# A change to a kernel

A Trainium2 kernel in Tile. Each change is traced through the code before it is run; then its result is given, and at the end why.

## The inputs

From the reference program:

~~~python
D_MODEL = 1024
BATCH = 1
SEQ = 2048
DEPTH = 1
D_MIX = 2 * D_MODEL
D_MLSTM = D_MIX // 2
NH_MLSTM = 8
DH_MLSTM = D_MLSTM // NH_MLSTM
MLSTM_CHUNK = 128
D_LRU = D_MIX - D_MLSTM
NB_LRU = 8
BS_LRU = D_LRU // NB_LRU
LRU_C = 8.0
CONV_W = 4
N_EXPERTS = 32
N_GROUPS = 8
EXPERTS_PER_GROUP = N_EXPERTS // N_GROUPS
TOP_K = 2
D_FF = D_MODEL // 2
MOE_BLOCK = 128
DEEPNORM_ALPHA = (2 * DEPTH) ** 0.25
DEEPNORM_BETA = (8 * DEPTH) ** -0.25
LN_EPS = 1e-5
N_IN = 4 * D_MLSTM + 2 * NH_MLSTM + 2 * D_LRU
IN_SPLITS = (2 * D_MLSTM, 3 * D_MLSTM, 4 * D_MLSTM, 4 * D_MLSTM + NH_MLSTM,
             4 * D_MLSTM + 2 * NH_MLSTM, 4 * D_MLSTM + 2 * NH_MLSTM + D_LRU)
kernel_name = "hymba_mlstm_rglru_deepnorm_grouped_moe"
~~~

The reference program's inputs, by name, type and shape:

~~~text
x: float32 [1, 2048, 1024]
c: float32 [1, 1024]
w_ada: float32 [1, 1024, 6144]
b_ada: float32 [1, 6144]
w_in: float32 [1, 1024, 6160]
b_in: float32 [1, 6160]
w_conv_m: float32 [1, 4, 2048]
b_conv_m: float32 [1, 2048]
mh_norm_g: float32 [1, 1024]
w_conv_r: float32 [1, 4, 1024]
b_conv_r: float32 [1, 1024]
w_a: float32 [1, 8, 128, 128]
b_a: float32 [1, 1024]
w_x: float32 [1, 8, 128, 128]
b_x: float32 [1, 1024]
lru_lambda: float32 [1, 1024]
lru_norm_g: float32 [1, 1024]
w_out: float32 [1, 2048, 1024]
w_router: float32 [1024, 32]
b_router: float32 [32]
w_gate: float32 [1, 32, 1024, 512]
w_up: float32 [1, 32, 1024, 512]
w_down: float32 [1, 32, 512, 1024]
ln_g: float32 [1, 2, 1024]
ln_b: float32 [1, 2, 1024]
~~~

## The kernel

This version passes the check below. Parts that the changes do not touch are left out, as marked.

~~~python
import math
import concourse.bass as bass
import concourse.tile as tile
from concourse import mybir
from concourse.masks import make_identity
F32 = mybir.dt.float32
F32R = mybir.dt.float32r
I32 = mybir.dt.int32
AF = mybir.ActivationFunctionType
ALU = mybir.AluOpType
PSUM = bass.MemoryType.PSUM
DRAM = bass.MemoryType.DRAM
P = 128
D = 1024
S = 2048
KD = D // P
NT = S // P
CH = 512
NCHUNK = S // CH
JC = CH // P
NH = 8
EPS = 1e-5
ALPHA = 2.0 ** 0.25
NE = 32
DFF = 512
BIG = 1e30
GC0 = math.sqrt(2.0 / math.pi)
GC1 = GC0 * 0.044715
# ... lines 29 to 34 stand in the diff
    mask = cn["mask"]
    tri = cn["tri"]
    ones = cn["ones"]
    expm = cn["mhalf"]
    tiny = cn["tiny"]
    w_in = A["w_in"][0]
    import contextlib
    es = contextlib.ExitStack()
    with es:
        kp = es.enter_context(tc.tile_pool(name="kp", bufs=1))
        sp = es.enter_context(tc.tile_pool(name="sp", bufs=4))
        xp = es.enter_context(tc.tile_pool(name="xp", bufs=4))
        ps = es.enter_context(tc.tile_pool(name="ps", bufs=1, space=PSUM))
        start = tc.tile_pool(name="start", bufs=1)
        stp = start.__enter__()
        def mm(*a, **k):
            tc.keep_in_program_order(nc.tensor.matmul(*a, **k))
        def tpose(o, i, idn=ident):
            tc.keep_in_program_order(nc.tensor.transpose(o, i, idn))
        def X(shape=(P, D)):
            return xp.tile(list(shape), F32, tag="x", name="x")
        def T(tag, bufs=1, shape=(P, CH), dt=F32):
            return tp.tile(list(shape), dt, tag=tag, name=tag, bufs=bufs)
        def pacc():
            return ps.tile([P, CH], F32, tag="acc", name="acc", bufs=3)
        def ptr():
            return ps.tile([P, CH], F32, tag="tr", name="tr", bufs=2)
        stA = stp.tile([P, P], F32, name="stA")
        nc.sync.dma_start(stA[96:104], A["c"].rearrange("o (k p) -> (o k) p", p=P))
        nc.sync.dma_start(stA[0:64], A["w_conv_m"][0].rearrange("k (n p) -> k n p", p=P))
        nc.sync.dma_start(stA[64:96], A["w_conv_r"][0].rearrange("k (n p) -> k n p", p=P))
        nc.sync.dma_start(stA[104:120], A["b_ada"][0, 0:2 * D].rearrange("(n p) -> n p", p=P))
        nc.sync.dma_start(stA[120:128], A["lru_lambda"][0].rearrange("(n p) -> n p", p=P))
        zt = {}
        def load_x(c):
            zt[c] = []
            for j in range(JC):
                x = X()
                r0 = c * CH + j * P
                nc.sync.dma_start(x, A["x"][0, r0:r0 + P, :])
                zt[c].append(x)
        def norm_x(c):
            for x in zt[c]:
# ... lines 78 to 80 left out
                mv = sp.tile([P, 2], F32, tag="mv", name="mv")
                nc.vector.bn_aggr(mv, st.rearrange("p a b -> p (a b)"))
                rs = sp.tile([P, 1], F32, tag="rs", name="rs")
                nc.vector.tensor_scalar(rs, mv[:, 1:2], EPS, None, ALU.add)
                nc.gpsimd.tensor_tensor(rs, rs, expm[:, 0:1], ALU.pow)
                nc.vector.tensor_scalar(x, x, mv[:, 0:1], rs, ALU.subtract, ALU.mult)
        load_x(0)
        wa_t = []
        for k in range(KD):
            wa = stp.tile([P, 2 * D], F32, tag="wa", name="wa", bufs=4)
            nc.sync.dma_start(wa, A["w_ada"][0, k * P:(k + 1) * P, 0:2 * D])
            wa_t.append(wa)
        stB = stp.tile([P, P], F32, name="stB")
        nc.gpsimd.memset(stB, 0.0)
        for lo, n, src in ((0, 32, A["b_in"][0, 0:4096]), (32, 16, A["b_in"][0, 4112:6160]),
                           (48, 16, A["b_conv_m"][0]), (64, 8, A["b_conv_r"][0]),
                           (72, 8, A["b_a"][0]), (80, 8, A["b_x"][0]),
                           (88, 8, A["mh_norm_g"][0]), (96, 8, A["lru_norm_g"][0])):
            nc.sync.dma_start(stB[lo:lo + n], src.rearrange("(n p) -> n p", p=P))
        colA = kp.tile([P, P], F32, name="colA")
        colB = kp.tile([P, P], F32, name="colB")
        for st, col in ((stA, colA), (stB, colB)):
            t = ptr()
            tpose(t[:, :P], st, ident)
# ... lines 105 to 135 left out
        nc.vector.tensor_scalar(cn["gcol"][:, 0:8], colB[:, 88:96], 0.5, None, ALU.mult)
        nc.vector.tensor_copy(cn["gcol"][:, 8:16], colB[:, 96:104])
# ... lines 138 to 169 left out
        for i in range(2):
            v_ = kp.tile([P, JC, 130], F32, name=f"vaug{i}")
            nc.gpsimd.memset(v_[:, :, 128:130], 1.0)
            vaug.append(v_)
        decb = kp.tile([P, 2, NH, JC], F32, name="decb")
        colsC = [kp.tile([P, JC, 24], F32, name=f"colsC{i}") for i in range(2)]
        gcar = kp.tile([NH, 1], F32, name="gcar")
        nc.gpsimd.memset(gcar, 0.0)
        bif = kp.tile([40, 1], F32, name="bif")
        nc.gpsimd.memset(bif, 0.0)
        stk = kp.tile([40, CH], F32, name="stk")
        nc.gpsimd.memset(stk, 0.0)
        wif = stp.tile([P, KD * 40], F32, name="wif").rearrange("p (k n) -> p k n", n=40)
# ... lines 183 to 185 left out
        nc.sync.dma_start(bif[0:8], A["b_in"][0, 4096:4104].rearrange("(h o) -> h o", o=1))
        nc.sync.dma_start(bif[32:40], A["b_in"][0, 4104:4112].rearrange("(h o) -> h o", o=1))
        ifh = kp.tile([P, KD, 40], F32R, name="ifh")
        ifl = kp.tile([P, KD, 40], F32R, name="ifl")
        nc.scalar.activation(ifh, wif, AF.Copy)
        nc.vector.tensor_sub(ifl, wif, ifh.bitcast(F32))
        start.__exit__(None, None, None)
        tp = es.enter_context(tc.tile_pool(name="tp", bufs=1))
        rp = es.enter_context(tc.tile_pool(name="rp", bufs=2))
        wp = es.enter_context(tc.tile_pool(name="wp", bufs=5))
        up = es.enter_context(tc.tile_pool(name="up", bufs=2))
        uT = {}
        def emit_uT(c):
            uh = up.tile([P, KD, CH], F32R, tag="uh", name="uh")
            ul = up.tile([P, KD, CH], F32R, tag="ul", name="ul")
            uT[c] = (uh, ul)
            return [lambda ks=ks: emit_uT_k(c, ks) for ks in ((0, 1), (2, 3), (4, 5), (6, 7))]
        def emit_uT_k(c, ks):
            uh, ul = uT[c]
            for k in ks:
                t = ptr()
                for j in range(JC):
                    tpose(t[:, j * P:(j + 1) * P], zt[c][j][:, k * P:(k + 1) * P])
                u = T("th" if k % 2 else "y", 1 if k % 2 else 2)
                nc.scalar.activation(uh[:, k, :], t, AF.Identity, scale=sc1[:, k:k + 1], bias=sh1[:, k:k + 1])
                nc.scalar.activation(u, t, AF.Identity, scale=sc1[:, k:k + 1], bias=sh1[:, k:k + 1])
                nc.vector.tensor_sub(ul[:, k, :], u, uh[:, k, :].bitcast(F32))
        seq = []
        for half in range(2):
            for h in range(NH):
                for base in (4112, 5136, 0, 1024, 2048, 3072):
                    seq.append(base + h * P)
        wq = {}
        wstate = {"next": 0, "free": 5}
        def load_w(most=99):
            while wstate["free"] > 0 and wstate["next"] < min(len(seq), most):
                i = wstate["next"]
                col = seq[i]
                raw = rp.tile([P, KD, P], F32, tag="raw", name="raw")
                nc.sync.dma_start(raw, w_in[:, col:col + P].rearrange("(k p) n -> p k n", p=P))
                wh = wp.tile([P, KD, P], F32R, tag="wh", name="wh")
                wl = wp.tile([P, KD, P], F32R, tag="wl", name="wl")
                nc.scalar.activation(wh, raw, AF.Copy)
                nc.vector.tensor_sub(wl, raw, wh.bitcast(F32))
                wq[i] = (wh, wl)
                wstate["next"] += 1
                wstate["free"] -= 1
        def proj(wh, wl, c, m=P):
            uh, ul = uT[c]
            p = pacc()
            n = 0
            for k in range(KD):
                for a, b in ((wh, ul), (wh, uh), (wl, uh)):
# ... lines 239 to 253 stand in the diff
            nc.scalar.activation(ift, p[0:40], AF.Identity, bias=bif)
            cc_ = colsC[c % 2]
            r = {}
            def g1():
                t = ptr()[:, :JC * 40].rearrange("p (j n) -> p j n", n=40)
                for j in range(JC):
                    tpose(t[:, j, :], ift[:, j * P:(j + 1) * P], ident[:40, :40])
                r["i"] = t[:, :, 0:8]
                f = sp.tile([P, JC, NH], F32, tag="gf", name="gf", bufs=1)
# ... lines 263 to 265 left out
                nc.vector.scalar_tensor_tensor(f, f, 0.0, z, ALU.min, ALU.subtract)
                r["lf"] = f
            def g2():
                pb = ptr()[:, 480:480 + JC * NH].rearrange("p (j n) -> p j n", n=NH)
                mm(pb, tri, r["lf"], start=True, stop=True)
# ... lines 271 to 275 left out
            def g3():
                t = ptr()
                for j in range(JC):
                    tpose(t[0:40, j * P:(j + 1) * P], r["ab"][:, j, :])
                a, b, g = T("l1", 1)[0:NH], T("l2", 1)[0:NH], T("l3", 1)[0:NH]
                nc.scalar.activation(a, t[0:8], AF.Copy)
                nc.scalar.activation(b, t[32:40], AF.Copy)
                mp = sp.tile([NH, JC], F32, tag="mp", name="mp")
                nc.vector.tensor_copy(mp[:, 0:1], gcar)
                for j in range(JC):
                    js = slice(j * P, (j + 1) * P)
                    e_ = (j + 1) * P
                    nc.vector.tensor_tensor_scan(g[:, js], ones[0:NH], a[:, js], mp[:, j:j + 1], ALU.mult, ALU.max)
                    nxt = mp[:, j + 1:j + 2] if j < JC - 1 else gcar
                    nc.vector.tensor_add(nxt, g[:, e_ - 1:e_], b[:, e_ - 1:e_])
                g3_ = g.rearrange("h (j t) -> h j t", t=P)
                nc.sync.dma_start(rows_dram[0, :, c * CH:(c + 1) * CH], g)
# ... lines 293 to 295 left out
                nc.sync.dma_start(rows_dram[1, :, c * CH:(c + 1) * CH], wi)
                dc = sp.tile([NH, JC], F32, tag="dc", name="dc")
                nc.vector.tensor_sub(dc, mp, g[:, P - 1:CH:P])
                nc.scalar.activation(dc, dc, AF.Exp)
                nc.sync.dma_start(dec_dram[c], dc)
                nc.sync.dma_start(decb[:, c % 2], dec_dram[c:c + 1].to_broadcast([P, NH, JC]))
# ... lines 302 to 305 left out
                nc.scalar.activation(stk[32:40], b, AF.Exp, scale=-1.0)
            def g4():
                t = ptr()[:, :JC * 40].rearrange("p (j n) -> p j n", n=40)
                for j in range(JC):
                    tpose(t[:, j, :], stk[:, j * P:(j + 1) * P], ident[:40, :40])
                nc.vector.tensor_copy(cc_[:, :, 8:16], t[:, :, 0:8])
                nc.vector.tensor_scalar(cc_[:, :, 16:24], t[:, :, 32:40], SQRT_DH, None, ALU.mult)
            at(1, g1)
            at(2, g2)
            at(3, g3)
            at(5, g4)
            end_slot()
        def conv(x, w0, w1, w2, w3, bias, tag):
            y = T(tag, 2)
            nc.gpsimd.tensor_scalar(y, x[:, 0:CH], w0, bias, ALU.mult, ALU.add)
            for s_, w in ((1, w1), (2, w2), (3, w3)):
                nc.vector.scalar_tensor_tensor(y, x[:, s_:s_ + CH], w, y, ALU.mult, ALU.add)
            return y
        def evac_halo(p, hi, bias, tag):
# ... lines 325 to 329 left out
        def head(h, c, W):
# ... lines 331 to 338 left out
            for nm in ("q", "k"):
# ... lines 340 to 345 left out
                th = T("th", 1)
# ... lines 347 to 403 left out
            def p3():
                for pr in range(JC // 2):
# ... lines 406 to 413 left out
                    mv = sp.tile([P, 2, 2], F32, tag="mv2", name="mv2")
# ... lines 415 to 441 left out
        def lru(b, c, W):
# ... lines 443 to 455 left out
            g2 = T("l4", 1)
# ... lines 457 to 494 left out
            def q3():
# ... lines 496 to 499 left out
                nc.scalar.activation(y, t2, AF.Copy)
                nc.sync.dma_start(y_dram[8 + b, :, c * CH:(c + 1) * CH], y)
            at(1, q1)
            at(4, q2)
            at(6, q3)
            end_slot()
        def ada_part(i):
            acc = X()
            for k in range(KD):
                wa = X()
                nc.sync.dma_start(wa, A["w_ada"][0, k * P:(k + 1) * P, (2 + i) * D:(3 + i) * D])
                if k == 0:
                    nc.vector.tensor_scalar(acc, wa, cc[:, 0:1], None, ALU.mult)
                else:
                    nc.vector.scalar_tensor_tensor(acc, wa, cc[:, k:k + 1], acc, ALU.mult, ALU.add)
            row = X()[0:1]
            nc.sync.dma_start(row, A["b_ada"][:, (2 + i) * D:(3 + i) * D])
            for q in range(2):
                p = pacc()
                mm(p[0:1], ones[:, 0:1], acc[:, q * CH:(q + 1) * CH], start=True, stop=True)
                nc.vector.tensor_add(row[:, q * CH:(q + 1) * CH], row[:, q * CH:(q + 1) * CH], p[0:1])
            if i == 2:
                nc.vector.tensor_scalar(row, row, 1.0, None, ALU.add)
            nc.sync.dma_start(mods_dram[i:i + 1], row)
# ... lines 524 to 530 left out
        def take(names, last):
            W = {}
            for nm in names:
# ... lines 534 to 539 left out
                W[nm] = (*wq.pop(i), done)
            return W
        def unit(f, idx, cs, names):
            last = [False]
            W = take(names, last)
            for n, c in enumerate(cs):
                last[0] = (n == len(cs) - 1)
                yield
                f(idx, c, W)
        for half in range(2):
            cs = (2 * half, 2 * half + 1)
            if half == 0:
                for q, f in enumerate(emit_uT(1)):
                    at(min(q, 2), f)
            gates(cs[0])
            for n in range(NH):
                for k, _ in enumerate(unit(lru, n, cs, ("x", "g"))):
                    if n == 0 and k == 0 and half == 1:
                        for q, f in enumerate(emit_uT(3)):
                            at(min(q // 2, 1), f)
                    if n == 0 and k == 1:
                        gates(cs[1])
                for k, _ in enumerate(unit(head, n, cs, ("q", "k", "v", "o"))):
                    if half == 0 and n == NH - 1 and k == 1:
                        for q, f in enumerate(emit_uT(2)):
                            at(q, f)
                if half == 0 and n < 4:
                    ada_part(n)
                if half == 0 and n == NH - 2:
                    load_x(2)
                    norm_x(2)
# ... lines 571 to 598 stand in the diff
        nc.gpsimd.iota(it32, pattern=[[1, NE]], base=0, channel_multiplier=0, allow_small_or_imprecise_dtypes=True)
        it8b = kp.tile([P, 8], F32, name="it8b")
        it32b = kp.tile([P, NE], F32, name="it32b")
        nc.vector.tensor_scalar(it8b, it8, 64.0, None, ALU.add)
# ... lines 603 to 682 stand in the diff
                for k in range(4):
# ... lines 684 to 695 stand in the diff
            nc.vector.tensor_add(sel, aff, brow)
            v = sel.rearrange("p (g b) -> p g b", b=2)
            hi = sp.tile([P, 16], F32, tag="hi", name="hi")
            lo = sp.tile([P, 16], F32, tag="lo", name="lo")
            nc.vector.tensor_max(hi, v[:, :, 0], v[:, :, 1])
            nc.vector.tensor_tensor(lo, v[:, :, 0], v[:, :, 1], ALU.min)
            h2 = hi.rearrange("p (g a) -> p g a", a=2)
            l2 = lo.rearrange("p (g a) -> p g a", a=2)
            gs = sp.tile([P, 8], F32, tag="gs", name="gs")
            g2 = sp.tile([P, 8], F32, tag="g2", name="g2")
            g3 = sp.tile([P, 8], F32, tag="g3", name="g3")
            nc.vector.tensor_max(gs, h2[:, :, 0], h2[:, :, 1])
            nc.vector.tensor_tensor(g2, h2[:, :, 0], h2[:, :, 1], ALU.min)
            nc.vector.tensor_max(g3, l2[:, :, 0], l2[:, :, 1])
            nc.vector.tensor_max(g2, g2, g3)
            nc.vector.tensor_add(gs, gs, g2)
            def first(vals, n, it, itb, tag):
                m = sp.tile([P, 1], F32, tag="m" + tag, name="m" + tag)
                nc.vector.tensor_reduce(m, vals, mybir.AxisListType.X, ALU.max)
                c = sp.tile([P, n], F32, tag="c" + tag, name="c" + tag)
                nc.vector.tensor_scalar(c, vals, m, -64.0, ALU.is_ge, ALU.mult)
                nc.vector.tensor_add(c, c, itb)
                nc.vector.tensor_reduce(m, c, mybir.AxisListType.X, ALU.min)
                nc.vector.tensor_scalar(c, it, m, None, ALU.is_equal)
                return c, m
            og, _ = first(gs, 8, it8, it8b, "g")
            nc.vector.tensor_scalar(og, og, 1.0, BIG, ALU.subtract, ALU.mult)
            nc.vector.tensor_add(sel.rearrange("p (g e) -> p g e", e=4), sel.rearrange("p (g e) -> p g e", e=4),
                                 bc(og[:, :, None], [P, 8, 4]))
# ... lines 725 to 731 stand in the diff
                nc.vector.tensor_reduce(gt[:, j:j + 1], tmp, mybir.AxisListType.X, ALU.add)
# ... lines 733 to 775 stand in the diff
        ps = es.enter_context(tc.tile_pool(name="ps3", bufs=2, space=PSUM))
        def mm(*a, **k):
            tc.keep_in_program_order(nc.tensor.matmul(*a, **k))
        def tpose(o, i, idn=ident):
            tc.keep_in_program_order(nc.tensor.transpose(o, i, idn))
# ... lines 781 to 787 stand in the diff
            while nload[0] < min(upto, 12 * NE):
                e, i = divmod(nload[0], 12)
                t = rp.tile([P, D], F32, tag="raw", name="raw")
                if i < 8:
                    k = i // 2
                    src = A["w_up" if i % 2 else "w_gate"][0, e, 256 * k:256 * (k + 1), :]
                    nc.sync.dma_start(t.rearrange("p (k f) -> p k f", f=DFF), src.rearrange("(k p) f -> p k f", p=P))
                else:
                    nc.sync.dma_start(t, A["w_down"][0, e, P * (i - 8):P * (i - 7), :])
                raws[nload[0]] = t
                nload[0] += 1
        def split(e, a, b):
            hs = []
            for i in range(12 * e + a, 12 * e + b):
                load(i + 1)
                t = raws.pop(i)
                h = wp.tile([P, D], F32R, tag="wh", name="wh")
                lo = wp.tile([P, D], F32R, tag="wl", name="wl")
                nc.scalar.activation(h, t, AF.Copy)
                nc.vector.tensor_sub(lo, t, h.bitcast(F32))
# ... lines 808 to 824 stand in the diff
                pt = ps.tile([P, CH], F32, tag="tr", name="tr", bufs=2)
                for k in range(4):
                    kk = 4 * q + k
                    tpose(pt[:, k * P:(k + 1) * P], xg[:, kk * P:(kk + 1) * P])
# ... lines 829 to 837 stand in the diff
                if ks[0] == 0:
                    pg[half] = [ps.tile([P, CH], F32, tag="gu", name="gu", bufs=4)[:, 0:256] for _ in range(2)]
                for k in ks:
                    fs = slice((k % 2) * DFF + 256 * half, (k % 2) * DFF + 256 * half + 256)
                    ws = w[2 * (k // 2):2 * (k // 2) + 2]
                    for pp, (wh, wl) in zip(pg[half], ws):
                        mm(pp, xl[:, k, :], wh[:, fs], start=(k == 0), stop=False)
                    for pp, (wh, wl) in zip(pg[half], ws):
                        mm(pp, xh[:, k, :], wl[:, fs], start=False, stop=False)
# ... lines 847 to 855 stand in the diff
                pt = ps.tile([P, CH], F32, tag="tr", name="tr", bufs=2)[:, 0:256]
                for k in range(2):
                    tpose(pt[:, k * P:(k + 1) * P], hd[:, k * P:(k + 1) * P])
                hh = tp.tile([P, 256], F32R, tag="hh", name="hh", bufs=2)
                hl = tp.tile([P, 256], F32R, tag="hl", name="hl", bufs=2)
                nc.scalar.activation(hh, pt, AF.Copy)
                nc.vector.tensor_sub(hl, pt, hh.bitcast(F32))
                for k in range(2):
                    hT[2 * half + k] = (hh[:, k * P:(k + 1) * P], hl[:, k * P:(k + 1) * P])
            def down(k):
                dh, dl = w[8 + k]
                hh, hl = hT[k]
                for n in range(2):
                    ns = slice(n * CH, (n + 1) * CH)
                    mm(pd[n], hl, dh[:, ns], start=(k == 0), stop=False)
                    mm(pd[n], hh, dl[:, ns], start=False, stop=False)
                    mm(pd[n], hh, dh[:, ns], start=False, stop=(k == 3))
            gu(0, range(0, 8))
            hd = silu(0)
            gu(1, range(0, 6))
            hid_t(hd, 0)
            gu(1, range(6, 8))
            hd = silu(1)
            pd = [ps.tile([P, CH], F32, tag="pd", name="pd", bufs=2) for _ in range(2)]
            down(0)
            down(1)
            hid_t(hd, 1)
# ... lines 883 to 894 stand in the diff
        w = split(0, 0, LOOK)
        for e in range(NE):
# ... lines 897 to 943 stand in the diff
            mv = sp.tile([P, 2], F32, tag="mv", name="mv")
            nc.vector.bn_aggr(mv, st.rearrange("p a b -> p (a b)"))
# ... lines 946 to 957 stand in the diff
        cp = es.enter_context(tc.tile_pool(name="cp", bufs=1))
        dp = es.enter_context(tc.tile_pool(name="dp", bufs=1, space=DRAM))
        cn = consts(tc, cp)
        y_dram = dp.tile([16, P, S], F32, name="y_dram")
# ... lines 962 to 975 stand in the diff
    ident = cp.tile([P, P], F32, name="ident")
    make_identity(nc, ident)
    ones = cp.tile([P, P], F32, name="ones")
    nc.gpsimd.memset(ones, 1.0)
    mask = cp.tile([P, P], F32, name="mask")
    nc.gpsimd.memset(mask, 0.0)
    nc.gpsimd.affine_select(mask, mask, pattern=[[1, P]], compare_op=ALU.is_ge, fill=BIG, base=0,
                            channel_multiplier=-1)
    tri = cp.tile([P, P], F32, name="tri")
    nc.gpsimd.affine_select(tri, ones, pattern=[[1, P]], compare_op=ALU.is_ge, fill=0.0, base=0,
                            channel_multiplier=-1)
    cn["tri"] = tri
    mhalf = cp.tile([P, 8], F32, name="mhalf")
    nc.gpsimd.memset(mhalf, -0.5)
# ... lines 990 to 996 stand in the diff
_INS = ["x", "c", "w_ada", "b_ada", "w_in", "b_in", "w_conv_m", "b_conv_m", "mh_norm_g", "w_conv_r", "b_conv_r",
        "w_a", "b_a", "w_x", "b_x", "lru_lambda", "lru_norm_g", "w_out", "w_router", "b_router",
        "w_gate", "w_up", "w_down", "ln_g", "ln_b"]
def kernel(**inputs):
    import numpy as np
    import concourse.bacc as bacc
    from concourse.bass_utils import run_bass_kernel_spmd
    nc = bacc.Bacc("TRN2", target_bir_lowering=False, num_devices=1)
    arrays, A = {}, {}
    for name in _INS:
        a = np.ascontiguousarray(inputs[name])
        arrays[f"in_{name}_dram"] = a
        A[name] = nc.dram_tensor(f"in_{name}_dram", a.shape, mybir.dt.from_np(a.dtype), kind="ExternalInput").ap()
    out = nc.dram_tensor("out_0_dram", (1, S, D), F32, kind="ExternalOutput").ap()
    with tile.TileContext(nc) as tc:
        program(tc, A, out)
    r = run_bass_kernel_spmd(nc, [arrays], core_ids=[0])
    return r.results[0]["out_0_dram"]
~~~

## The check

Each version is built for the chip and then run in the instruction-level simulator with its race detector on. The run must end, and the outputs must be finite and agree with the reference within bounds. A version can fail by a data race, a semaphore race, a deadlock, NaN or inf, wrong values, a read of memory that it has not written, or a refusal by the build. The simulator fills memory that was never written with NaN and refuses most reads of bytes that still belong to an earlier tile. Tile gives a tile its slot at its first write; tiles of one tag take their slots in the order in which the code first writes them, while other ready work may be reordered; a deadlock over slots is found when the kernel is built. The race detector takes semaphore waits and drains, with what follows from them, as order. Queue order serves between TensorE's matmuls and transposes, except in the row-tile case below; on another engine it does not order a compute instruction's write after an earlier compute instruction's read, whatever the distance. It also counts as data races, when nothing orders them, two engines on one PSUM bank and 32-partition quadrant, reads included; two matmuls from different row tiles of one tiling mode into one bank and quadrant; and two Pool instructions in which different Q7 cores both read or both write the same 16 partitions, the cores being counted from each operand's start partition. A wait on an engine's compute instruction covers its earlier compute instructions. Most reads of SBUF or PSUM bytes last written under another tensor's name are refused, padding included.

## Change 1, to the kernel above

~~~diff
--- before.py
+++ after.py
@@ -29,6 +29,20 @@
 SQRT_DH = math.sqrt(128.0)
 def bc(ap, shape):
     return ap.to_broadcast(shape)
+class Slots:
+    def __init__(self):
+        self.n = 0
+        self.pieces = {}
+    def at(self, d, f):
+        self.pieces.setdefault(self.n + d, []).append(f)
+    def end(self):
+        n = self.n
+        self.n += 1
+        for f in self.pieces.pop(n, []):
+            f()
+    def drain(self):
+        while self.pieces:
+            self.end()
 def mixer_phase(tc, A, cn, y_dram, rows_dram, dec_dram, mods_dram):
     nc = tc.nc
     ident = cn["ident"]
@@ -239,15 +253,8 @@
                     mm(p[:m], a[:, k, :], b[:, k, :], start=(n == 0), stop=(n == 3 * KD - 1))
                     n += 1
             return p
-        slot = [0]
-        pieces = {}
-        def at(d, f):
-            pieces.setdefault(slot[0] + d, []).append(f)
-        def end_slot():
-            n = slot[0]
-            slot[0] += 1
-            for f in pieces.pop(n, []):
-                f()
+        slots = Slots()
+        at, end_slot = slots.at, slots.end
         def gates(c):
             p = proj(ifh, ifl, c, 40)
             ift = T("l1", 1)[0:40]
@@ -571,28 +578,64 @@
             if half == 0:
                 load_x(3)
                 norm_x(3)
-        while pieces:
-            end_slot()
-def out_phase(tc, A, cn, y_dram, mods_dram, x1_dram, u2_dram, list_dram):
+        slots.drain()
+def out_phase(tc, A, cn, y_dram, mods_dram, z_dram, u2_dram, list_dram):
     nc = tc.nc
-    ident, ones, tri, expm, gcol, gates = (cn[k] for k in ("ident", "ones", "tri", "mhalf", "gcol", "gates"))
+    ident, ones, tri, expm, gcol = (cn[k] for k in ("ident", "ones", "tri", "mhalf", "gcol"))
     from contextlib import ExitStack
     with ExitStack() as es:
-        wop = es.enter_context(tc.tile_pool(name="wop", bufs=1))
-        rp = es.enter_context(tc.tile_pool(name="rp2", bufs=2))
         kp = es.enter_context(tc.tile_pool(name="kp2", bufs=1))
         tp = es.enter_context(tc.tile_pool(name="tp2", bufs=2))
         sp = es.enter_context(tc.tile_pool(name="sp2", bufs=2))
+        rp = es.enter_context(tc.tile_pool(name="rp2", bufs=2))
+        wop = es.enter_context(tc.tile_pool(name="wop", bufs=1))
         ps = es.enter_context(tc.tile_pool(name="ps2", bufs=2, space=PSUM))
+        slots = Slots()
         def mm(*a, **k):
             tc.keep_in_program_order(nc.tensor.matmul(*a, **k))
         def tpose(o, i, idn=ident):
             tc.keep_in_program_order(nc.tensor.transpose(o, i, idn))
-        fill = tp.tile([P, D], F32, tag="u2", name="fill").bitcast(I32)[:, 0:512]
-        nc.gpsimd.iota(fill, pattern=[[0, 4], [1, P]], base=2 * S, channel_multiplier=0)
-        nc.sync.dma_start(list_dram.rearrange("(p f) o -> p (f o)", f=512), fill)
-        ids = kp.tile([P, 2, NT], I32, name="ids")
-        nc.gpsimd.iota(ids, pattern=[[S, 2], [P, NT]], base=0, channel_multiplier=1)
+        woh = [None] * 16
+        wol = [None] * 16
+        for m in range(16):
+            woh[m] = wop.tile([P, D], F32R, name=f"woh{m}")
+            wol[m] = wop.tile([P, D], F32R, name=f"wol{m}")
+        order = list(range(15, -1, -1))
+        def load_wo(m, i):
+            tag = "x" if i % 2 else "u2"
+            raw = tp.tile([P, D], F32, tag=tag, name=tag, bufs=2)
+            nc.sync.dma_start(raw, A["w_out"][0, m * P:(m + 1) * P, :])
+            nc.scalar.activation(woh[m], raw, AF.Copy, scale=gcol[:, m:m + 1])
+            nc.vector.scalar_tensor_tensor(wol[m], raw, gcol[:, m:m + 1], woh[m].bitcast(F32),
+                                           ALU.mult, ALU.subtract)
+        ysp = {}
+        def load_y(t):
+            hs = {}
+            for q in (1, 0):
+                raw = rp.tile([P, 8, P], F32, tag="yr", name="yr", bufs=2)
+                nc.sync.dma_start(raw, y_dram[8 * q:8 * q + 8, :, t * P:(t + 1) * P].rearrange("k p t -> p k t"))
+                h = rp.tile([P, 8, P], F32R, tag="yh", name="yh", bufs=3)
+                lo = rp.tile([P, 8, P], F32R, tag="yl", name="yl", bufs=3)
+                nc.scalar.activation(h, raw, AF.Copy)
+                nc.vector.tensor_sub(lo, raw, h.bitcast(F32))
+                hs[q] = (h, lo)
+            ysp[t] = hs
+        for i, m in enumerate(order[:2]):
+            load_wo(m, i)
+        load_y(0)
+        for i, m in enumerate(order[2:]):
+            load_wo(m, i)
+        rowt = {}
+        for nm, src in (("g1", mods_dram[0:1]), ("sh2", mods_dram[1:2]), ("sc2", mods_dram[2:3]),
+                        ("lg", A["ln_g"][0, 0:1]), ("lb", A["ln_b"][0, 0:1])):
+            rowt[nm] = kp.tile([P, D], F32, name="row_" + nm)
+            nc.sync.dma_start(rowt[nm], src.to_broadcast([P, D]))
+        for nm in ("lg", "lb"):
+            nc.gpsimd.tensor_scalar(rowt[nm], rowt[nm], ALPHA, None, ALU.mult)
+        wr = kp.tile([P, KD, NE], F32, name="wr")
+        brow = kp.tile([P, NE], F32, name="brow")
+        nc.sync.dma_start(wr, A["w_router"].rearrange("(k p) n -> p k n", p=P))
+        nc.sync.dma_start(brow, A["b_router"].rearrange("(o n) -> o n", o=1).to_broadcast([P, NE]))
         it8 = kp.tile([P, 8], F32, name="it8")
         it32 = kp.tile([P, NE], F32, name="it32")
         nc.gpsimd.iota(it8, pattern=[[1, 8]], base=0, channel_multiplier=0, allow_small_or_imprecise_dtypes=True)
@@ -603,80 +646,58 @@
         nc.vector.tensor_scalar(it32b, it32, 64.0, None, ALU.add)
         macc = kp.tile([P, NE], F32, name="macc")
         nc.gpsimd.memset(macc, 0.0)
-        wr = kp.tile([P, KD, NE], F32, name="wr")
-        brow = kp.tile([P, NE], F32, name="brow")
-        woh, wol = [], []
-        for m in range(16):
-            tag = "x" if m % 2 else "u2"
-            raw = tp.tile([P, D], F32, tag=tag, name=tag, bufs=2)
-            nc.sync.dma_start(raw, A["w_out"][0, m * P:(m + 1) * P, :])
-            h = wop.tile([P, D], F32R, name=f"woh{m}")
-            lo = wop.tile([P, D], F32R, name=f"wol{m}")
-            nc.scalar.activation(h, raw, AF.Copy, scale=gcol[:, m:m + 1])
-            nc.vector.scalar_tensor_tensor(lo, raw, gcol[:, m:m + 1], h.bitcast(F32), ALU.mult, ALU.subtract)
-            woh.append(h)
-            wol.append(lo)
-        rowt = {}
-        for nm, src in (("g1", mods_dram[0:1]), ("sh2", mods_dram[1:2]), ("sc2", mods_dram[2:3]),
-                        ("lg", A["ln_g"][0, 0:1]), ("lb", A["ln_b"][0, 0:1])):
-            rowt[nm] = kp.tile([P, D], F32, name="row_" + nm)
-            nc.sync.dma_start(rowt[nm], src.to_broadcast([P, D]))
-        nc.sync.dma_start(wr, A["w_router"].rearrange("(k p) n -> p k n", p=P))
-        nc.sync.dma_start(brow, A["b_router"].rearrange("(o n) -> o n", o=1).to_broadcast([P, NE]))
-        ysp = {}
-        def load_y(t):
-            hs = []
-            for q in range(2):
-                raw = rp.tile([P, 8, P], F32, tag="yr", name="yr", bufs=2)
-                nc.sync.dma_start(raw, y_dram[8 * q:8 * q + 8, :, t * P:(t + 1) * P].rearrange("k p t -> p k t"))
-                h = rp.tile([P, 8, P], F32R, tag="yh", name="yh", bufs=3)
-                lo = rp.tile([P, 8, P], F32R, tag="yl", name="yl", bufs=3)
-                nc.scalar.activation(h, raw, AF.Copy)
-                nc.vector.tensor_sub(lo, raw, h.bitcast(F32))
-                hs.append((h, lo))
-            ysp[t] = hs
-        def stats(x):
+        src = kp.tile([P, NT, 2, 2], I32, name="src")
+        nc.gpsimd.iota(src[:, :, :, 0], pattern=[[P, NT], [2 * S, 2]], base=0, channel_multiplier=1)
+        srcf = src.bitcast(F32)
+        def rstd(mv, eps):
+            rs = sp.tile([P, 1], F32, tag="rs", name="rs")
+            nc.vector.tensor_scalar(rs, mv[:, 1:2], eps, None, ALU.add)
+            nc.gpsimd.tensor_tensor(rs, rs, expm[:, 0:1], ALU.pow)
+            return rs
+        def stats(x, eps):
             st = sp.tile([P, 2, 6], F32, tag="st", name="st")
             for i in range(2):
                 nc.vector.bn_stats(st[:, i, :], x[:, i * 512:(i + 1) * 512])
             mv = sp.tile([P, 2], F32, tag="mv", name="mv")
             nc.vector.bn_aggr(mv, st.rearrange("p a b -> p (a b)"))
-            rs = sp.tile([P, 1], F32, tag="rs", name="rs")
-            nc.vector.tensor_scalar(rs, mv[:, 1:2], EPS, None, ALU.add)
-            nc.gpsimd.tensor_tensor(rs, rs, expm[:, 0:1], ALU.pow)
-            return mv, rs
+            return mv, rstd(mv, eps)
         def project(t):
             x = tp.tile([P, D], F32, tag="x", name="x", bufs=2)
             nc.sync.dma_start(x, A["x"][0, t * P:(t + 1) * P, :])
             po = [ps.tile([P, CH], F32, tag=f"po{n}", name=f"po{n}", bufs=2) for n in range(2)]
             hs = ysp.pop(t)
-            for m in range(16):
+            for i, m in enumerate(order):
                 h, lo = hs[m // 8]
                 k = m % 8
                 for n in range(2):
                     ns = slice(n * CH, (n + 1) * CH)
-                    mm(po[n], lo[:, k, :], woh[m][:, ns], start=(m == 0), stop=False)
+                    mm(po[n], lo[:, k, :], woh[m][:, ns], start=(i == 0), stop=False)
                 for n in range(2):
                     ns = slice(n * CH, (n + 1) * CH)
                     mm(po[n], h[:, k, :], wol[m][:, ns], start=False, stop=False)
-                    mm(po[n], h[:, k, :], woh[m][:, ns], start=False, stop=(m == 15))
+                    mm(po[n], h[:, k, :], woh[m][:, ns], start=False, stop=(i == 15))
+                if i in (3, 7, 11):
+                    slots.end()
             u = tp.tile([P, D], F32, tag="u2", name="u2", bufs=2)
             for n in range(2):
                 ns = slice(n * CH, (n + 1) * CH)
                 nc.vector.tensor_mul(u[:, ns], po[n], rowt["g1"][:, ns])
                 nc.vector.scalar_tensor_tensor(x[:, ns], x[:, ns], ALPHA, u[:, ns], ALU.mult, ALU.add)
-            mv, rs = stats(x)
-            nc.vector.tensor_scalar(x, x, mv[:, 0:1], rs, ALU.subtract, ALU.mult)
-            nc.vector.tensor_mul(x, x, rowt["lg"])
-            nc.gpsimd.tensor_add(x, x, rowt["lb"])
-            nc.sync.dma_start(x1_dram[t * P:(t + 1) * P, :], x)
-            mv, rs = stats(x)
-            nc.vector.tensor_scalar(u, x, mv[:, 0:1], rs, ALU.subtract, ALU.mult)
-            nc.vector.tensor_mul(u, u, rowt["sc2"])
-            nc.gpsimd.tensor_add(u, u, rowt["sh2"])
+            mv, rs = stats(x, EPS)
+            nc.vector.scalar_tensor_tensor(x, x, mv[:, 0:1], rowt["lg"], ALU.subtract, ALU.mult)
+            nc.vector.scalar_tensor_tensor(x, x, rs, rowt["lb"], ALU.mult, ALU.add)
+            nc.sync.dma_start(z_dram[t * P:(t + 1) * P, :], x)
+            mv, rs = stats(x, EPS * ALPHA * ALPHA)
+            nc.vector.scalar_tensor_tensor(u, x, mv[:, 0:1], rowt["sc2"], ALU.subtract, ALU.mult)
+            nc.vector.scalar_tensor_tensor(u, u, rs, rowt["sh2"], ALU.mult, ALU.add)
             nc.sync.dma_start(u2_dram[t * P:(t + 1) * P, :], u)
-            return u
-        def route(t, u):
+            r = {}
+            slots.at(3, lambda: route1(t, u, r))
+            slots.at(4, lambda: route2(t, r))
+            slots.at(5, lambda: route3(t, r))
+            slots.at(7, lambda: route4(t, r))
+            slots.end()
+        def route1(t, u, r):
             uT = tp.tile([P, KD, P], F32, tag="u2T", name="u2T", bufs=1)
             for q in range(2):
                 pt = ps.tile([P, CH], F32, tag="tr", name="tr", bufs=2)
@@ -684,12 +705,17 @@
                     kk = 4 * q + k
                     tpose(pt[:, k * P:(k + 1) * P], u[:, kk * P:(kk + 1) * P])
                 nc.scalar.activation(uT[:, 4 * q:4 * q + 4, :], pt.rearrange("p (k t) -> p k t", t=P), AF.Copy)
+            r["uT"] = uT
+        def route2(t, r):
             pr = ps.tile([P, CH], F32, tag="rt", name="rt", bufs=2)
             for k in range(KD):
-                mm(pr[0:NE, 0:P], wr[:, k, :], uT[:, k, :], start=(k == 0), stop=(k == KD - 1))
+                mm(pr[0:NE, 0:P], wr[:, k, :], r["uT"][:, k, :], start=(k == 0), stop=(k == KD - 1))
             aT = sp.tile([NE, P], F32, tag="aT", name="aT")
             nc.scalar.activation(aT, pr[0:NE, 0:P], AF.Sigmoid)
-            tpose(pr[:, P:P + NE], aT, ident[:NE, :NE])
+            r["pr"], r["aT"] = pr, aT
+        def route3(t, r):
+            pr = r["pr"]
+            tpose(pr[:, P:P + NE], r["aT"], ident[:NE, :NE])
             aff = sp.tile([P, NE], F32, tag="aff", name="aff")
             nc.vector.tensor_copy(aff, pr[:, P:P + NE])
             sel = sp.tile([P, NE], F32, tag="sel", name="sel")
@@ -725,7 +751,10 @@
             o1, i1 = first(sel, NE, it32, it32b, "1")
             nc.vector.scalar_tensor_tensor(sel, o1, -3.0 * BIG, sel, ALU.mult, ALU.add)
             o2, i2 = first(sel, NE, it32, it32b, "2")
-            gt = gates[:, t, :]
+            M = sp.tile([P, NE], F32, tag="M", name="M")
+            nc.vector.tensor_add(M, o1, o2)
+            r["M"], r["o"] = M, ((o1, i1), (o2, i2))
+            gt = sp.tile([P, 2], F32, tag="gt", name="gt")
             tmp = sp.tile([P, NE], F32, tag="tmp", name="tmp")
             for j, o in ((0, o1), (1, o2)):
                 nc.vector.tensor_mul(tmp, aff, o)
@@ -733,43 +762,45 @@
             den = sp.tile([P, 1], F32, tag="den", name="den")
             nc.vector.tensor_add(den, gt[:, 0:1], gt[:, 1:2])
             nc.vector.reciprocal(den, den)
-            nc.vector.tensor_scalar(gt, gt, den, None, ALU.mult)
-            M = sp.tile([P, NE], F32, tag="M", name="M")
-            nc.vector.tensor_add(M, o1, o2)
-            rk = pr[:, 192:192 + NE]
-            mm(rk, tri, M, start=True, stop=False)
+            nc.vector.tensor_scalar(srcf[:, t, :, 1], gt, den, None, ALU.mult)
+        def route4(t, r):
+            rk = r["pr"][:, 192:192 + NE]
+            mm(rk, tri, r["M"], start=True, stop=False)
             mm(rk, ones, macc, start=False, stop=True)
-            for j, (o, i) in enumerate(((o1, i1), (o2, i2))):
+            for j, (o, i) in enumerate(r["o"]):
+                tmp = sp.tile([P, NE], F32, tag="tmp", name="tmp")
                 nc.vector.tensor_mul(tmp, rk, o)
-                r = sp.tile([P, 1], F32, tag="r", name="r")
-                nc.vector.tensor_reduce(r, tmp, mybir.AxisListType.X, ALU.add)
-                nc.vector.tensor_scalar(r, r, 1.0, None, ALU.subtract)
-                nc.vector.scalar_tensor_tensor(r, i, float(S), r, ALU.mult, ALU.add)
+                q = sp.tile([P, 1], F32, tag="r", name="r")
+                nc.vector.tensor_reduce(q, tmp, mybir.AxisListType.X, ALU.add)
+                nc.vector.tensor_scalar(q, q, 1.0, None, ALU.subtract)
                 ri = sp.tile([P, 1], I32, tag="ri", name="ri", bufs=4)
-                nc.vector.tensor_copy(ri, r)
+                nc.vector.scalar_tensor_tensor(ri, i, float(S), q, ALU.mult, ALU.add)
                 nc.gpsimd.indirect_dma_start(
                     out=list_dram, out_offset=bass.IndirectOffsetOnAxis(ap=ri[:, :1], axis=0),
-                    in_=ids[:, j, t:t + 1], in_offset=None)
-            nc.vector.tensor_add(macc, macc, M)
-        load_y(0)
-        pend = None
+                    in_=src[:, t, j, :], in_offset=None)
+            nc.vector.tensor_add(macc, macc, r["M"])
+        fill = tp.tile([P, D], F32, tag="u2T", name="fill", bufs=1).bitcast(I32)
+        nc.gpsimd.memset(fill, 0)
+        nc.gpsimd.iota(fill.rearrange("p (q f c) -> p q f c", q=4, c=2)[:, :, :, 0], pattern=[[0, 4], [1, P]],
+                       base=S, channel_multiplier=0)
+        nc.sync.dma_start(list_dram.rearrange("(p f) c -> p (f c)", p=P), fill)
+        zero = tp.tile([P, D], F32, tag="u2T", name="zero", bufs=1)
+        nc.gpsimd.memset(zero, 0.0)
+        nc.sync.dma_start(z_dram[S:S + P, :], zero)
         for t in range(NT):
             if t + 1 < NT:
                 load_y(t + 1)
-            u = project(t)
-            if pend is not None:
-                route(*pend)
-            pend = (t, u)
-        route(*pend)
+            project(t)
+        slots.drain()
         pc = ps.tile([P, CH], F32, tag="rt", name="rt", bufs=2)
         mm(pc[:, 0:NE], ones, macc, start=True, stop=True)
         nc.vector.tensor_copy(cn["cnt"], pc[:, 0:NE])
-def moe_phase(tc, A, cn, u2_dram, list_dram, y2_dram, nstat=4):
+def moe_phase(tc, A, cn, u2_dram, list_dram, z_dram, mods_dram, nstat=4):
     nc = tc.nc
     ident, cnt = cn["ident"], cn["cnt"]
     from contextlib import ExitStack
     with ExitStack() as es:
-        rp = es.enter_context(tc.tile_pool(name="rp3", bufs=7))
+        rp = es.enter_context(tc.tile_pool(name="rp3", bufs=6))
         wp = es.enter_context(tc.tile_pool(name="wp3", bufs=16))
         tp = es.enter_context(tc.tile_pool(name="tp3", bufs=2))
         sp = es.enter_context(tc.tile_pool(name="sp3", bufs=4))
@@ -781,7 +812,7 @@
         nblk = sp.tile([P, NE], I32, name="nblk", bufs=1)
         nc.vector.tensor_scalar(nblk, cnt, P - 1, None, ALU.add)
         nc.vector.tensor_scalar(nblk, nblk, 7, None, ALU.arith_shift_right)
-        RAW = 7
+        RAW = 6
         raws = {}
         nload = [0]
         def load(upto):
@@ -808,17 +839,20 @@
                 hs.append((h, lo))
                 load(i + 1 + RAW)
             return hs
+        g2row = tp.tile([P, D], F32, name="g2row", bufs=1)
+        nc.sync.dma_start(g2row, mods_dram[3:4].to_broadcast([P, D]))
         def fetch(off, v=""):
-            idx = sp.tile([P, 1], I32, tag="idx" + v, name="idx", bufs=4)
+            idx = sp.tile([P, 2], I32, tag="idx" + v, name="idx", bufs=3)
             nc.sync.dma_start(idx, list_dram[bass.ds(off, P), :])
-            tok = sp.tile([P, 1], I32, tag="tok" + v, name="tok", bufs=4)
-            nc.vector.tensor_scalar(tok, idx, S - 1, None, ALU.bitwise_and)
-            xg = tp.tile([P, D], F32, tag="xg" + v, name="xg", bufs=1)
+            rows = sp.tile([P, 2], I32, tag="rows" + v, name="rows", bufs=3)
+            nc.vector.tensor_scalar(rows[:, 0:1], idx[:, 0:1], S - 1, None, ALU.bitwise_and)
+            nc.vector.tensor_scalar(rows[:, 1:2], idx[:, 0:1], 2 * S - 1, None, ALU.bitwise_and)
+            xg = tp.tile([P, D], F32, tag="xg" + v, name="xg", bufs=2 if v else 1)
             nc.gpsimd.indirect_dma_start(out=xg, out_offset=None, in_=u2_dram,
-                                         in_offset=bass.IndirectOffsetOnAxis(ap=tok[:, :1], axis=0))
-            return idx, xg, v
+                                         in_offset=bass.IndirectOffsetOnAxis(ap=rows[:, :1], axis=0))
+            return (idx, rows), xg, v
         def turn(f):
-            idx, xg, v = f
+            ir, xg, v = f
             xh = tp.tile([P, KD, P], F32R, tag="xh" + v, name="xh", bufs=1 if v else 2)
             xl = tp.tile([P, KD, P], F32R, tag="xl" + v, name="xl", bufs=1 if v else 2)
             for q in range(2):
@@ -829,9 +863,9 @@
                 p3 = pt.rearrange("p (k t) -> p k t", t=P)
                 nc.scalar.activation(xh[:, 4 * q:4 * q + 4, :], p3, AF.Copy)
                 nc.vector.tensor_sub(xl[:, 4 * q:4 * q + 4, :], p3, xh[:, 4 * q:4 * q + 4, :].bitcast(F32))
-            return idx, xh, xl
+            return ir, xh, xl, v
         def block(w, f, filler=None):
-            idx, xh, xl = f
+            (idx, rows), xh, xl, v = f
             hT = {}
             pg = {}
             def gu(half, ks):
@@ -847,9 +881,8 @@
                         mm(pp, xh[:, k, :], wh[:, fs], start=False, stop=(k == KD - 1))
             def silu(half):
                 g, u = pg[half]
-                th = tp.tile([P, 256], F32, tag="th", name="th", bufs=2)
-                nc.scalar.activation(th, g, AF.Tanh, scale=0.5)
-                nc.vector.scalar_tensor_tensor(th, th, 1.0, g, ALU.add, ALU.mult)
+                th = tp.tile([P, 256], F32, tag="th", name="th", bufs=1)
+                nc.scalar.activation(th, g, AF.Silu)
                 nc.vector.tensor_mul(th, th, u)
                 return th
             def hid_t(hd, half):
@@ -883,12 +916,16 @@
             nxt = filler() if filler else None
             down(2)
             down(3)
-            yo = tp.tile([P, D], F32, tag="yo", name="yo", bufs=2)
+            yo = tp.tile([P, D], F32, tag="yo" + v, name="yo", bufs=1)
             for n in range(2):
-                nc.scalar.activation(yo[:, n * CH:(n + 1) * CH], pd[n], AF.Copy, scale=0.5)
-            nc.gpsimd.indirect_dma_start(out=y2_dram, out_offset=bass.IndirectOffsetOnAxis(ap=idx[:, :1], axis=0),
-                                         in_=yo, in_offset=None)
-            return nxt
+                ns = slice(n * CH, (n + 1) * CH)
+                nc.vector.scalar_tensor_tensor(yo[:, ns], pd[n], idx.bitcast(F32)[:, 1:2], g2row[:, ns],
+                                               ALU.mult, ALU.mult)
+            return nxt, (yo, rows)
+        def store(o):
+            yo, rows = o
+            nc.gpsimd.indirect_dma_start(out=z_dram, out_offset=bass.IndirectOffsetOnAxis(ap=rows[:, 1:2], axis=0),
+                                         in_=yo, in_offset=None, compute_op=ALU.add)
         LOOK = 4
         load(RAW)
         cur = turn(fetch(0))
@@ -897,47 +934,47 @@
             w += split(e, LOOK, 12)
             if e + 1 < NE:
                 f = fetch((e + 1) * S)
-                nxt = block(w, cur, lambda: turn(f))
+                nxt, o = block(w, cur, lambda: turn(f))
                 wn = split(e + 1, 0, LOOK)
             else:
-                block(w, cur)
+                _, o = block(w, cur)
                 nxt = wn = None
             n = nc.values_load(cnt[0:1, e:e + 1], min_val=0, max_val=S)
-            def more(b):
-                with tc.If(n > b * P):
-                    if b < nstat:
-                        block(w, turn(fetch(e * S + b * P, "i")))
-                        more(b + 1)
+            def more(b, f):
+                t = turn(f)
+                if b + 1 < nstat:
+                    nf = fetch(e * S + (b + 1) * P, "i")
+                store(block(w, t)[1])
+                with tc.If(n > (b + 1) * P):
+                    if b + 1 < nstat:
+                        more(b + 1, nf)
                     else:
                         nb = nc.values_load(nblk[0:1, e:e + 1], min_val=0, max_val=S // P)
                         with tc.For_i(nstat, nb, 1) as i:
-                            block(w, turn(fetch(i * P + e * S, "i")))
-            more(1)
+                            store(block(w, turn(fetch(i * P + e * S, "i")))[1])
+            with tc.If(n > P) as cmp:
+                f = fetch(e * S + P, "i")
+                store(o)
+                more(1, f)
+            with cmp.Else():
+                store(o)
             cur, w = nxt, wn
-def last_phase(tc, A, cn, x1_dram, y2_dram, mods_dram, out):
+def last_phase(tc, A, cn, z_dram, out):
     nc = tc.nc
-    expm, gates = cn["mhalf"], cn["gates"]
+    expm = cn["mhalf"]
     from contextlib import ExitStack
     with ExitStack() as es:
         kp = es.enter_context(tc.tile_pool(name="kp4", bufs=1))
-        tp = es.enter_context(tc.tile_pool(name="tp4", bufs=4))
+        tp = es.enter_context(tc.tile_pool(name="tp4", bufs=6))
         sp = es.enter_context(tc.tile_pool(name="sp4", bufs=4))
         rowt = {}
-        for nm, src in (("g2", mods_dram[3:4]), ("lg", A["ln_g"][0, 1:2]), ("lb", A["ln_b"][0, 1:2])):
+        for nm, src in (("lg", A["ln_g"][0, 1:2]), ("lb", A["ln_b"][0, 1:2])):
             rowt[nm] = kp.tile([P, D], F32, name="row_" + nm)
             nc.sync.dma_start(rowt[nm], src.to_broadcast([P, D]))
         for t in range(NT):
             ts = slice(t * P, (t + 1) * P)
             x = tp.tile([P, D], F32, tag="x", name="x")
-            nc.sync.dma_start(x, x1_dram[ts, :])
-            ya = tp.tile([P, D], F32, tag="ya", name="ya")
-            nc.sync.dma_start(ya, y2_dram[t * P:(t + 1) * P, :])
-            yb = tp.tile([P, D], F32, tag="yb", name="yb")
-            nc.sync.dma_start(yb, y2_dram[S + t * P:S + (t + 1) * P, :])
-            nc.scalar.activation(ya, ya, AF.Copy, scale=gates[:, t, 0:1])
-            nc.vector.scalar_tensor_tensor(ya, yb, gates[:, t, 1:2], ya, ALU.mult, ALU.add)
-            nc.gpsimd.tensor_mul(ya, ya, rowt["g2"])
-            nc.vector.scalar_tensor_tensor(x, x, ALPHA, ya, ALU.mult, ALU.add)
+            nc.sync.dma_start(x, z_dram[ts, :])
             st = sp.tile([P, 2, 6], F32, tag="st", name="st")
             for i in range(2):
                 nc.vector.bn_stats(st[:, i, :], x[:, i * 512:(i + 1) * 512])
@@ -946,12 +983,9 @@
             rs = sp.tile([P, 1], F32, tag="rs", name="rs")
             nc.vector.tensor_scalar(rs, mv[:, 1:2], EPS, None, ALU.add)
             nc.gpsimd.tensor_tensor(rs, rs, expm[:, 0:1], ALU.pow)
-            nb = sp.tile([P, 1], F32, tag="nb", name="nb")
-            nc.vector.scalar_tensor_tensor(nb, mv[:, 0:1], -1.0, rs, ALU.mult, ALU.mult)
-            nc.scalar.activation(x, x, AF.Identity, scale=rs, bias=nb)
-            nc.vector.tensor_mul(x, x, rowt["lg"])
-            nc.vector.tensor_add(x, x, rowt["lb"])
-            nc.sync.dma_start(out[0, ts, :], x)
+            nc.vector.scalar_tensor_tensor(x, x, mv[:, 0:1], rowt["lg"], ALU.subtract, ALU.mult)
+            nc.vector.scalar_tensor_tensor(x, x, rs, rowt["lb"], ALU.mult, ALU.add)
+            nc.scalar.dma_start(out[0, ts, :], x)
 def program(tc, A, out):
     from contextlib import ExitStack
     with ExitStack() as es:
@@ -962,14 +996,13 @@
         rows_dram = dp.tile([2, NH, S], F32, name="rows_dram")
         dec_dram = dp.tile([NCHUNK, NH, JC], F32, name="dec_dram")
         mods_dram = dp.tile([4, D], F32, name="mods_dram")
-        x1_dram = dp.tile([S, D], F32, name="x1_dram")
+        z_dram = dp.tile([S + P, D], F32, name="z_dram")
         u2_dram = dp.tile([S, D], F32, name="u2_dram")
-        list_dram = dp.tile([NE * S, 1], I32, name="list_dram")
-        y2_dram = dp.tile([2 * S + P, D], F32, name="y2_dram")
+        list_dram = dp.tile([NE * S, 2], I32, name="list_dram")
         mixer_phase(tc, A, cn, y_dram, rows_dram, dec_dram, mods_dram)
-        out_phase(tc, A, cn, y_dram, mods_dram, x1_dram, u2_dram, list_dram)
-        moe_phase(tc, A, cn, u2_dram, list_dram, y2_dram)
-        last_phase(tc, A, cn, x1_dram, y2_dram, mods_dram, out)
+        out_phase(tc, A, cn, y_dram, mods_dram, z_dram, u2_dram, list_dram)
+        moe_phase(tc, A, cn, u2_dram, list_dram, z_dram, mods_dram)
+        last_phase(tc, A, cn, z_dram, out)
 def consts(tc, cp):
     nc = tc.nc
     cn = {}
@@ -990,7 +1023,6 @@
     tiny = cp.tile([P, 1], F32, name="tiny")
     nc.gpsimd.memset(tiny, 1e-34)
     cn["gcol"] = cp.tile([P, 16], F32, name="gcol")
-    cn["gates"] = cp.tile([P, NT, 2], F32, name="gates")
     cn["cnt"] = cp.tile([P, NE], I32, name="cnt")
     cn.update(ident=ident, ones=ones, mask=mask, mhalf=mhalf, tiny=tiny)
     return cn
~~~

### Trace

1. Hunks in order.
- `Slots` replaces the mixer's closures, with the same logic.
- `out_phase` opening: `w_out` is loaded in reversed `order` through tags "x"/"u2", `load_y` runs q=1 first, and `lg`/`lb` are scaled by ALPHA on Pool.
- `src` I32 [P,NT,2,2] holds id and gate, with the view `srcf`.
- `project`: fused norms, output to `z_dram`, routing deferred to slots 3, 4, 5, 7.
- `route1..4`: tags u2T, "tr", "rt", M, tmp, ri.
- `fill` and `zero` on tag u2T (bufs 1).
- `moe_phase`: rp3 and RAW go to 6. New `g2row`, idx/rows bufs 3, "xgi" bufs 2, Silu with th bufs 1, `yo+v`, and an accumulating `store`.
- `more` is restructured with If/Else.
- `last_phase` reads `z_dram` and stores from the ACT queue.
- DRAM: `z_dram` [2176,1024], `list_dram` [65536,2]; `gates` is removed.

2. Slot timing. Each `project` calls `end` four times: i=3, 7, 11 and the final one. For t the `at` calls see n=4t+3, so the pieces sit at 4t+6, 4t+7, 4t+8, 4t+10.
- Trip t+1 ends slots 4t+4..4t+7. route1(t) runs at i=11, before `u = tp.tile(... "u2")` of t+1, and route2(t) at the final end.
- route3(t) runs at i=3 of t+2, route4(t) at i=11 of t+2, sharing slot 4t+10 with route1(t+1).
- For t=15 the pieces are 66, 67, 68, 70, and route3(14), route4(14) sit at 64, 66. `drain` runs all of them.

3. Can a tag run out of slots?
- "u2" (2): u(t) is last read in t+1, before u(t+1) is written.
- "rt" (2): pr(t) lives from 4t+7 to 4t+10, pr(t+1) starts at 4t+11.
- M, c1, c2, m1, m2 live from 4t+8 to 4t+10, and their next allocation is 4t+12.
- uT lives from 4t+6 to 4t+7. `fill` and `zero` come earlier and are released by their DMAs.
- "yh"/"yl" (3): load_y(0) takes two and load_y(1) q=1 the third. q=0 of load_y(1) waits for q=1 of t=0, read by m=15..8. Those matmuls need woh15..8, whose ACT and DVE writes are written before load_y(1).
- PSUM is po0 2 + po1 2 + tr 2 + rt 2 = 8 banks. No cycle forms.

4. Accumulation flags. `start=(i == 0)` opens each po bank. The route matmuls in between write "rt" and "tr" tiles in other banks, so the po written-bits survive. In pr, `mm(rk, tri, r["M"], start=True` clears bits only, after `aff` was copied out. `macc` is updated at route4(t), before route4(t+1) reads it.

5. Shapes and first writers. `fill` is 1024 I32 per partition, and `list_dram` has 65536·2/128 = 1024. Row p·512+q·128+f gets id S+f and gate bits 0 from the memset, so any aligned block of 128 padding rows has distinct ids. `src[...,0]` comes from the iota with ids p+128t+4096j. `srcf[:, t, :, 1]` comes from route3(t), before the scatter in route4(t). `srcf` is a view of the same tile. Rows 2048..2175 of `z_dram` are written by `zero`, and every `yo` column is written.

6. Index masks. `& (S-1)` gives the token for j=0 and j=1, and f for padding. `& (2*S-1)` maps 4096+tok to tok and keeps 2048+f. Top-2 experts differ, since `-3.0 * BIG` removes o1, so a token appears once per expert list. The Trainium skill, "DMA: Bandwidth & Descriptors", requires unique destination indices in one scatter and issue from GpSimd for accumulation; both hold. It also warns about two accumulates on the same bytes. Every `store` names the whole pool tile `z_dram` as output, so Tile's tracking puts a completion wait between them and before the `last_phase` reads.

7. Arithmetic.
- z = ((x−m)·αg)·rs + αb = α·x1.
- LN of α·x1 with eps α²·EPS equals LN of x1.
- Old: (tanh(g/2)+1)·g·u with 0.5 at evacuation. New: Silu(g)·u with no 0.5. These are equal.
- The stores add gate·y·g2, giving α·x1 + g2·Σ gate·y as before.
- Padding rows multiply finite values by gate 0.

8. Operand legality. `yo` has one PSUM input `pd[n]`, a pointer scalar, and `g2row` in SBUF. In `silu`, ACT reads `g` and DVE reads `u`, separate "gu" tiles in separate banks. The removed DVE read of `g` carried no needed order, since `tensor_mul(th, th, u)` still waits on ACT. `ri` is written as I32 from exact integers below 65536. Pool touches only SBUF.

9. Space per partition in `moe_phase`, in KiB:
- rp3 24 and wp3 128.
- g2row 4, xg 4, xgi 8.
- xh/xl 16, xhi/xli 8.
- th 1, hh/hl 4, yo/yoi 8.

The total is 205 KiB = 209,920 B. sp3 adds nblk 128 and 12 slots × 32 = 384. `cp` adds ident, ones, mask, tri 2,048, mhalf 32, tiny 32, gcol 64, cnt 128. The sum is 212,736 B. The old version summed to 28+128+8+24+2+4+8 = 202 KiB plus the small tiles. The Trainium skill, "SBUF — State Buffer", gives about 208 KiB = 212,992 B usable. The margin is 256 B: it fits by that figure, which is approximate. `out_phase` did not grow, since `fill` shares the 4 KiB u2T slot.

10. Tiles across If blocks. Old code kept every "i" tile inside one block and only read `w` from outside. New code has `o` (tags "yo", "rows") allocated outside and read in both branches. Its release can fall after the If/Else, and the next "yo" write is in block(e+1), outside. That closes.

11. The prefetch `nf`.
- more(1): `f` is xgi slot A, read by `turn` in the same block. `nf` takes slot B, and its only reader is inside `If(n > 2P)`.
- more(2), inside that If: `turn` reads B, and the new `nf` takes A, released at the outer level before the If. Its reader is in `If(n > 3P)`.
- more(3), inside that: `turn` reads A. No prefetch, as b+1 = 4 is not below nstat.
- The `For_i` inside `If(n > 4P)` calls `fetch(..., "i")` and needs an "xgi" slot.

Is one free there? B was allocated in the `n > P` block and A in the `n > 2P` block, and each was last read in a nested If. A Tile If block is scheduled as one unit. The release of an outer tile depends on all its accessors, here the whole nested If, which contains the `For_i`. A release inside the branch cannot serve, since the branch may be skipped. So both xgi slots are held until blocks finish that contain the third request.

12. The same count for "idxi"/"rowsi" (3). The b=1 tile is last read by `store` before the nested If, so it is free. The b=2 and b=3 tiles are held, which leaves one for the loop. "xhi", "xli" and "yoi" (1) are allocated and finished within one block before the next If. Only "xgi" is short: two held, one more asked, `bufs=2`.

13. Weighing. Values, initialisation, flags and DMA order close in steps 4 to 8. The slot cycle of step 11 is static: it arises at scheduling whatever `cnt` holds, so it would be met at build, before any run. The Trainium skill does not say where such a release is placed, and the finding rests on the If block being one unit. The 256 B margin of step 9 is the second risk, a refusal for space. The forecast is a deadlock over the "xgi" slots, found by the build.

Verdict before the run: it deadlocks (chance of passing: 42 in 100).

### Result

The version deadlocked.

~~~text
DeadlockException: Deadlock detected!
Tile xg_17286 (needed by I-17085, BassTileConditionalBlock from kernel.py::948) is waiting for a slot of tag 'xgi' of pool 'tp3' (bufs=2); all of that tag's slots are held by xg_16751, xg_16929.
If the tiles on a line above must be live at the same time, raise bufs= for their tag or give some of them another tag.
  line 1043, in kernel: with tile.TileContext(nc) as tc:
~~~

## Trying a fix

Step 11 found it: line 948 is `with tc.If(n > (b + 1) * P)`. By that count, xg_16751 and xg_16929 are the prefetched `nf` tiles, filling "xgi" (bufs=2), and xg_17286 is the loop's gather. The loop needs an unheld slot; "xg" supplies one without new bytes.

~~~diff
--- before.py
+++ after.py
@@ -842,5 +842,6 @@
         g2row = tp.tile([P, D], F32, name="g2row", bufs=1)
         nc.sync.dma_start(g2row, mods_dram[3:4].to_broadcast([P, D]))
-        def fetch(off, v=""):
+        def fetch(off, v="", ahead=True):
+            gv = v if ahead else ""
             idx = sp.tile([P, 2], I32, tag="idx" + v, name="idx", bufs=3)
             nc.sync.dma_start(idx, list_dram[bass.ds(off, P), :])
@@ -848,5 +849,5 @@
             nc.vector.tensor_scalar(rows[:, 0:1], idx[:, 0:1], S - 1, None, ALU.bitwise_and)
             nc.vector.tensor_scalar(rows[:, 1:2], idx[:, 0:1], 2 * S - 1, None, ALU.bitwise_and)
-            xg = tp.tile([P, D], F32, tag="xg" + v, name="xg", bufs=2 if v else 1)
+            xg = tp.tile([P, D], F32, tag="xg" + gv, name="xg", bufs=2 if gv else 1)
             nc.gpsimd.indirect_dma_start(out=xg, out_offset=None, in_=u2_dram,
                                          in_offset=bass.IndirectOffsetOnAxis(ap=rows[:, :1], axis=0))
@@ -952,5 +953,5 @@
                         nb = nc.values_load(nblk[0:1, e:e + 1], min_val=0, max_val=S // P)
                         with tc.For_i(nstat, nb, 1) as i:
-                            store(block(w, turn(fetch(i * P + e * S, "i")))[1])
+                            store(block(w, turn(fetch(i * P + e * S, "i", False)))[1])
             with tc.If(n > P) as cmp:
                 f = fetch(e * S + P, "i")
~~~

The single "xg" slot is free there: `turn(f)` for the next expert runs as the filler before the Ifs, and the next outer fetch is written after them. Both prefetches stay. "idxi" and "rowsi" still have a third slot for the loop, and "xhi", "xli" and "yoi" finish before each nested If. No bytes are added, so the 256 B margin of step 9 remains the main risk, followed by a race that the deadlock hid. Chance of passing: 77 in 100.

The patched version passed the check.

The run confirms that the loop's gather fits in the "xg" slot and that the build accepts the pools at the size counted in step 9; whether the data entered the `For_i` is not shown, and the patched version was not run on a chip. The patch cures the fault and keeps both prefetches. It gives up the separate tag: the next outer "xg" gather now also waits for the loop's tile.

## Why change 1 failed

The deciding rule comes from the message, with the run bearing it out: a conditional block claims slots as one unit, and an outer tile read inside it stays held until the block ends. Before the change, `block(w, turn(fetch(e * S + b * P, "i")))` wrote and read each "xgi" tile in one block before the next If, so none was held across it.

On a chip. The build stops while the instructions are being ordered, so no program exists and nothing reaches a chip.

The trace in hindsight. Step 11 decided it, with the right cause. Its release rule was an inference, as step 13 admitted; the message confirms it.

One false remark, step 9: "`out_phase` did not grow". `src` takes 256 B against 128 B for `ids`, `gt` adds 64 B and `gates` frees 128 B, a net growth of 64 B. Step 10's "only read `w` from outside" leaves out `ident`, `nblk` and the DRAM tiles; none of them shares a slot with a later tile.

The 212,736 B sum recounts. The patched version keeps every slot counted there and builds, so the 256 B margin was no fault. Steps 6 and 10 rested on assumed builder tracking; their lines stand in the patched version, whose build settles step 10; its pass shows step 6's order in the simulator only, on the path that the data took.

To carry over. When a tile is written outside a `tc.If` and read inside, count that tile as held until the whole If ends. Then `bufs` must be at least the held tiles of the tag plus the most that are live at once deeper inside, loops included.
